# A change to a kernel

A Trainium2 kernel in Tile. Each change is traced through the code before it is run; then its result is given, and at the end why.

## The inputs

From the reference program:

~~~python
D_MODEL = 1024
BATCH = 1
SEQ = 2048
DEPTH = 2
GRID_W = 64
CTX_LEN = 256
EPS = 1e-6
ROPE_THETA = 10000.0
Q_BLOCK = 128
A_HEADS = 8
A_NOPE = 64
A_ROPE = 32
A_V = 64
A_QK = A_NOPE + A_ROPE
KV_LORA = 256
Q_LORA = 768
A_WIDTH = A_HEADS * A_V
B_HEADS = 4
B_DK = 64
B_DV = 128
B_KW = B_HEADS * B_DK
B_WIDTH = B_HEADS * B_DV
GATE_RANK = 16
GATE_TAU = 16.0
CHUNK = 64
C_HEADS = 16
C_HD = 64
C_WIDTH = C_HEADS * C_HD
WIN_ROWS = 8
WIN_COLS = 16
EVEN_SPLITS = (Q_LORA, KV_LORA, A_ROPE, A_WIDTH, B_KW, B_KW, B_WIDTH, 2 * GATE_RANK, B_WIDTH)
EVEN_IN = sum(EVEN_SPLITS)
ODD_IN = 4 * C_WIDTH
N_EVEN = (DEPTH + 1) // 2
N_ODD = DEPTH // 2
kernel_name = "hybrid_mla_gla_natten_prefix_dit"
_drawn_inputs = setup_inputs
def setup_inputs(seed: int = 0) -> dict:
    key = jax.random.key(seed)
    ks = jax.random.split(key, 23)
    D = D_MODEL
    def normal(i, shape, s=1.0):
        return s * jax.random.normal(ks[i], shape, jnp.float32)
    def gain(i, shape):
        return 1.0 + normal(i, shape, 0.05)
    return {
        "x": normal(0, (BATCH, SEQ, D)),
        "c": normal(1, (BATCH, D)),
        "ctx": normal(2, (BATCH, CTX_LEN, D)),
        "c_ctx": normal(3, (D,)),
        "norm_g": gain(4, (DEPTH, D)),
        "ada_w": normal(5, (DEPTH, D, 3 * D), 0.5 * D ** -0.5),
        "ada_b": normal(6, (DEPTH, 3 * D), 0.02),
        "ev_w_in": normal(7, (N_EVEN, D, EVEN_IN), D ** -0.5),
        "ev_q_norm": gain(8, (N_EVEN, Q_LORA)),
        "ev_w_uq": normal(9, (N_EVEN, Q_LORA, A_HEADS * A_QK), Q_LORA ** -0.5),
        "ev_kv_norm": gain(10, (N_EVEN, KV_LORA)),
        "ev_w_ukv": normal(11, (N_EVEN, KV_LORA, A_HEADS * (A_NOPE + A_V)), KV_LORA ** -0.5),
        "ev_q_gain": gain(12, (N_EVEN, A_QK)),
        "ev_k_gain": gain(13, (N_EVEN, A_QK)),
        "ev_gate_w": normal(14, (N_EVEN, 2, GATE_RANK, B_KW), GATE_RANK ** -0.5),
        "ev_gate_b": normal(15, (N_EVEN, 2, B_KW), 0.1),
        "ev_gla_norm": gain(16, (N_EVEN, B_WIDTH)),
        "ev_w_out": normal(17, (N_EVEN, A_WIDTH + B_WIDTH, D), (A_WIDTH + B_WIDTH) ** -0.5),
        "od_w_in": normal(18, (N_ODD, D, ODD_IN), D ** -0.5),
        "od_q_gain": gain(19, (N_ODD, C_HD)),
        "od_k_gain": gain(20, (N_ODD, C_HD)),
        "od_rpb": normal(21, (N_ODD, C_HEADS, 2 * WIN_ROWS - 1, 2 * WIN_COLS - 1), 0.1),
        "od_w_out": normal(22, (N_ODD, C_WIDTH, D), C_WIDTH ** -0.5),
    }
def setup_inputs(seed=0):
    import zlib
    import numpy as np
    out = dict(_drawn_inputs(seed))
    spreads = {}
    factors = {'ctx': 3.381,
     'norm_g': 4.144,
     'ada_b': 3.806,
     'ev_q_norm': 8.0,
     'ev_w_uq': 6.519,
     'ev_kv_norm': 8.0,
     'ev_q_gain': 8.0,
     'ev_k_gain': 8.0,
     'ev_gate_b': 8.0,
     'ev_gla_norm': 7.983,
     'od_q_gain': 8.0,
     'od_k_gain': 8.0,
     'od_rpb': 8.0}
    for name, (base, spread) in spreads.items():
        noise = np.random.default_rng([zlib.crc32(name.encode()), seed]).standard_normal(out[name].shape)
        drawn = base * np.exp(spread * noise) if base else spread * noise
        out[name] = jnp.asarray(drawn.astype(out[name].dtype))
    for name, factor in factors.items():
        out[name] = (out[name] * factor).astype(out[name].dtype)
    return out
~~~

## The kernel

This version passes the check below. Parts that the changes do not touch are left out, as marked.

~~~python
import numpy as np
from contextlib import ExitStack
import concourse.bacc as _bacc
import concourse.bass as bass
import concourse.tile as tile
from concourse import mybir
from concourse.bass_utils import run_bass_kernel_spmd
from concourse.masks import make_identity
F32 = mybir.dt.float32
F32R = mybir.dt.float32r
AF = mybir.ActivationFunctionType
ALU = mybir.AluOpType
AX = mybir.AxisListType
PSUM = bass.MemoryType.PSUM
P = 128
D = 1024
KD = D // P
SEQ = 2048
CTX = 256
T = SEQ + CTX
NT = T // P
NCT = CTX // P
EPS = 1e-6
A_HEADS, A_NOPE, A_ROPE, A_V = 8, 64, 32, 64
A_QK = A_NOPE + A_ROPE
Q_LORA, KV_LORA = 768, 256
# ... lines 27 to 37 left out
    n, w, _ = AXES[ax]
# ... lines 39 to 65 left out
class Kern:
    HALF = slice(0, 512), slice(512, D)
    def __init__(self, tc, nc, ins, scr):
        self.tc, self.nc, self.i, self.scr = tc, nc, ins, scr
        self.n = 0
        self.ahead, self.later, self.calls, self.chain = [], [], 0, None
    def pool(self, es, name, bufs=1, space=None, **kw):
# ... lines 73 to 75 left out
    def tl(self, pool, shape, tag, dt=F32, bufs=None):
        self.n += 1
        kw = {} if bufs is None else {"bufs": bufs}
        return pool.tile(shape, dt, tag=tag, name=f"{tag}_{self.n}", **kw)
    def act(self, out, in_, func=AF.Copy, **kw):
        return self.nc.scalar.activation(out, in_, func, **kw)
# ... lines 82 to 85 left out
    def mm3(self, out, lhs, rhs, ks, start=True, stop=True):
# ... lines 87 to 89 left out
        for j, k in enumerate(ks):
# ... lines 91 to 93 left out
    def mm3_steps(self, out, lhs, rhs, ks, start=True, stop=True):
# ... lines 95 to 97 left out
        for j, k in enumerate(ks):
# ... lines 99 to 101 left out
    def weave(self, main, side, ratio, lag, head=0):
        due, done, over = -float(head * ratio), [], 0.0
        while True:
            with ExitStack() as es:
                n = len(done) - lag - 1 + int(over)
                if n >= 0:
                    es.enter_context(self.tc.issue_after(done[min(n, len(done) - 1)].ins))
# ... lines 109 to 112 left out
            while due >= 1:
# ... lines 114 to 117 left out
                else:
                    done.append(r)
        for _ in side:
# ... lines 121 to 133 left out
    def turn(self, n):
        while n and self.later:
            if next(self.later[0], self) is self:
                self.later.pop(0)
            else:
                n -= 1
    def drain(self):
        while self.ahead:
# ... lines 142 to 150 stand in the diff
        for n, (t, j) in enumerate(cells):
            last["t", t] = last["j", j] = n
        tiles = list(dict.fromkeys(t for t, _ in cells))
        for t in tiles[: self.hbufs]:
            if t not in hT:
                hT[t] = prep(t)
        for n, (t, j) in enumerate(cells):
            yield from cell(t, j)
            if last["j", j] == n and done:
# ... lines 160 to 166 stand in the diff
        g = self.nc.gpsimd
        g.tensor_scalar(out=out, in0=in_, scalar1=mul, scalar2=add, op0=ALU.mult, op1=ALU.add)
        shp = list(out.shape)
        return g.tensor_tensor(out=out, in0=out, in1=self.mhalf[:, : shp[1]], op=ALU.pow)
    def consts(self, es):
# ... lines 172 to 178 left out
        self.mhalf = self.tl(cp, [P, 8], "mhalf")
        nc.gpsimd.memset(self.mhalf[:], -0.5)
        self.ng = self.tl(cp, [P, 2, KD], "ng")
        nc.sync.dma_start(self.ng[:], self.i["norm_g"])
        self.modA = [self.tl(cp, [P, KD, 2], f"modA{l}") for l in range(2)]
        self.modB = [self.tl(cp, [P, KD, 2], f"modB{l}") for l in range(2)]
# ... lines 185 to 188 left out
        self.act(th[:], cond[:], AF.Tanh, scale=0.5)
        nc.vector.scalar_tensor_tensor(out=th[:], in0=th[:], scalar=1.0, in1=cond[:], op0=ALU.add, op1=ALU.mult)
        nc.vector.tensor_scalar(out=self.condT[:], in0=th[:], scalar1=0.5, scalar2=None, op0=ALU.mult)
        self.pick = self.tl(cp, [P, 2, 2], "pick")
        nc.gpsimd.memset(self.pick[:], 0.0)
        for c in range(2):
# ... lines 195 to 200 stand in the diff
        nc.sync.dma_start(bias[:], self.i["ada_bc"])
        wide = self.tl(sp, [P, KD, 64], "cond64", bufs=1)
        nc.gpsimd.memset(wide[:], 0.0)
        nc.vector.tensor_copy(wide[:, :, :2], self.condT[:])
        sel = self.tl(sp, [P, 2], "adasel", bufs=1)
        nc.vector.tensor_tensor(out=sel[:], in0=self.ident[:, :2], in1=self.ident[:, 64:66], op=ALU.add)
        for n, b in enumerate((0, 2, 1, 3)):
# ... lines 208 to 222 left out
            if b < 2:
                nc.vector.tensor_tensor(out=self.modB[0][:, s, :], in0=p3, in1=col(bias[:, 0, s]), op=ALU.add)
            else:
                m = self.modA[0][:, s, :]
                nc.vector.tensor_tensor(out=m, in0=p3, in1=col(bias[:, 1, s]), op=ALU.add)
                nc.vector.scalar_tensor_tensor(out=m, in0=m, scalar=1.0, in1=col(self.ng[:, 0, s]), op0=ALU.add, op1=ALU.mult)
    def ada_steps(self, jobs, sp, pp, tag):
        nc = self.nc
        for l, b in jobs:
            acc = [self.tl(sp, [P, 512], f"adac{c}", bufs=1) for c in range(2)]
            for k in range(KD):
                w = self.tl(sp, [P, 512], "adaw", bufs=2)
                nc.sync.dma_start(w[:], self.i["ada_w"][l, :, b, k, :])
                for c, a in enumerate(acc):
# ... lines 237 to 243 left out
            for c, a in enumerate(acc):
# ... lines 245 to 247 left out
    def ada_row(self, l, b, ps, sp, pp, tag):
# ... lines 249 to 253 left out
        if b < 4:
# ... lines 255 to 259 left out
            if b < 2:
                nc.vector.tensor_copy(self.modB[l][:, k0 : k0 + 4, :], pt3)
            else:
                nc.vector.scalar_tensor_tensor(
                    out=self.modA[l][:, k0 : k0 + 4, :], in0=pt3, scalar=1.0,
                    in1=self.ng[:, l, k0 : k0 + 4].unsqueeze(2).to_broadcast([P, 4, 2]),
                    op0=ALU.add, op1=ALU.mult)
        else:
            nc.sync.dma_start(self.gates[l, :, (b - 4) * 512 : (b - 4) * 512 + 512], row[:])
# ... lines 269 to 307 stand in the diff
        hi = self.tl(sp, [P, KD, P], "hhi", F32R, bufs=self.hbufs)
        lo = self.tl(sp, [P, KD, P], "hlo", F32R, bufs=self.hbufs)
        self.act(hi[:], h)
        nc.vector.tensor_tensor(out=lo[:], in0=h, in1=hi[:], op=ALU.subtract)
# ... lines 312 to 314 left out
        for _ in self.split_steps(d, 0, *a, **kw):
            pass
        return d[0]
    def split_steps(self, dst, key, wp, src, K, cols, tag, step, rows=None, stage=None, place=None, after=None):
        nc = self.nc
        sp, bufs, width = stage or (self.prp, self.wbufs, cols)
        if place is None:
            place = [self.tl(wp, [P, K, cols], tag + z, F32R, bufs=1) for z in "hl"]
        hi, lo = dst[key] = place
        for k0 in range(0, K, step):
            s = slice(k0, min(k0 + step, K))
            for c0 in range(0, cols, width):
                c = slice(c0, c0 + width)
                w = self.tl(sp, [P, s.stop - k0, width], "wraw", bufs=bufs)
                self.wload = nc.sync.dma_start(w[:], src[:, s, c])
                if rows is None:
                    with self.tc.issue_after(after().ins) if after else ExitStack():
                        self.act(hi[:, s, c], w[:])
                        nc.vector.tensor_tensor(out=lo[:, s, c], in0=w[:], in1=hi[:, s, c], op=ALU.subtract)
                    continue
                for k in range(s.start, s.stop):
                    x, r = w[:, k - k0, :], rows[:, k : k + 1]
                    self.act(hi[:, k, c], x, AF.Copy, scale=r)
                    nc.vector.scalar_tensor_tensor(out=lo[:, k, c], in0=x, scalar=r, in1=hi[:, k, c],
                                                   op0=ALU.mult, op1=ALU.subtract)
            yield
    def even_latent(self, ws, wrest, kept):
        nc, tc = self.nc, self.tc
        self.QA, self.KA = [self.scr(n, (2, A_HEADS, A_NOPE, T), F32) for n in ("QA", "KA")]
        self.QC, self.KC = [self.scr(n, (A_HEADS, 2, A_ROPE, T), F32) for n in ("QC", "KC")]
        self.QM = self.scr("QM", (A_HEADS, T), F32)
        self.Vn = self.scr("Vn", (P, NT, 512), F32)
        self.Un = self.scr("Un", (NT, P, 1568), F32)
        with ExitStack() as es:
            pp = self.pool(es, "epA", bufs=2, space=PSUM, reuse_waits="tile")
            px = ("px", 2)
# ... lines 351 to 357 stand in the diff
                for k in range(0, KD, 4):
                    w = self.tl(st, [P, 4, 512], "adaw", bufs=8)
                    nc.sync.dma_start(w[:, :, :LAT_CHUNK], self.i["w_lat"][:, 0, k : k + 4])
                    for n in range(0, 4, 2):
                        q = slice(k + n, k + n + 2)
                        self.act(hi[:, q, :], w[:, n : n + 2, :LAT_CHUNK])
                        nc.vector.tensor_tensor(out=lo[:, q, :], in0=w[:, n : n + 2, :LAT_CHUNK], in1=hi[:, q, :], op=ALU.subtract)
            wp = self.pool(es, "ewA", side="left", reuse_waits="tile")
            sp = self.pool(es, "esA", bufs=2, side="left", reuse_waits="tile")
            hT[1] = self.prep(0, 1, self.i["xin"], pp, px)
# ... lines 368 to 376 left out
            wuq = self.split_w(ws, self.i["w_uq"], 6, 768, "WU", 1, rows=vec[:, 0:6])
            wkv = self.split_w(wp, self.i["w_ukv"], 2, 1024, "wkv", 1, rows=vec[:, 6:8])
# ... lines 379 to 382 left out
            def gemm(*ts):
                us = {}
                for j in range(3):
                    for t in ts:
                        hi, lo = hT[t]
# ... lines 388 to 394 left out
                for t in ts:
                    parts = hT.pop(t)
                    if t >= NT - self.hbufs:
                        kept[t] = parts
                    scaled(t, us[t])
            def scaled(t, u):
                ss = self.tl(sp, [P, 4], "ssl")
                sq = self.tl(sp, [P, 512], "sql", bufs=1)
                self.act(sq[:, :512], u[:, :512], AF.Square, accum_out=ss[:, 0:1])
                self.act(sq[:, :256], u[:, 512:768], AF.Square, accum_out=ss[:, 3:4])
                nc.gpsimd.tensor_tensor(out=ss[:, 0:1], in0=ss[:, 0:1], in1=ss[:, 3:4], op=ALU.add)
                self.act(sq[:, :256], u[:, 768:1024], AF.Square, accum_out=ss[:, 1:2])
                self.act(sq[:, :32], u[:, 1024:], AF.Square, accum_out=ss[:, 2:3])
                self.rpow(ss[:, 0:1], ss[:, 0:1], 1.0 / Q_LORA, EPS)
                self.rpow(ss[:, 1:2], ss[:, 1:2], 1.0 / KV_LORA, EPS)
                nc.vector.tensor_scalar(out=u[:, :768], in0=u[:, :768], scalar1=ss[:, 0:1], scalar2=None, op0=ALU.mult)
                nc.vector.tensor_scalar(out=u[:, 768:1024], in0=u[:, 768:1024], scalar1=ss[:, 1:2], scalar2=None, op0=ALU.mult)
                lat[t] = (u, ss)
            def rope(out, src, z, t, heads):
                j = t - NCT
# ... lines 415 to 417 left out
                g.tensor_tensor(out=x[:], in0=src, in1=bc(gr[:, z, :]), op=ALU.mult)
# ... lines 419 to 426 left out
            def up(t):
                u, ss = lat.pop(t)
                lh = self.tl(sp, [P, 8, P], "lth", F32R, bufs=1)
                ll = self.tl(sp, [P, 8, P], "ltl", F32R, bufs=1)
                for g in range(2):
# ... lines 432 to 437 left out
                    nc.vector.tensor_tensor(out=ll[:, s, :], in0=ps[:], in1=lh[:, s, :], op=ALU.subtract)
# ... lines 439 to 458 left out
                if t >= NCT:
# ... lines 460 to 462 left out
                sq = self.tl(sp, [P, Q_LORA], "sql", bufs=1)
                sq3 = sq[:].rearrange("p (h d) -> p h d", h=8)
                self.act(sq3, qn[:], AF.Square)
                nc.vector.tensor_reduce(out=sk[:, 0, :], in_=sq3, axis=AX.X, op=ALU.add)
                self.rpow(sk[:, 0, :], sk[:, 0, :], 1.0 / A_QK, EPS)
                nc.vector.tensor_tensor(out=qn[:], in0=qn[:], in1=sk[:, 0, :].unsqueeze(2).to_broadcast([P, 8, A_QK]), op=ALU.mult)
                sq = self.tl(sp, [P, Q_LORA], "sql", bufs=1)
                sq3 = sq[:, :512].rearrange("p (h d) -> p h d", h=8)
                self.act(sq3, kn[:, :, :64], AF.Square)
                nc.vector.tensor_reduce(out=sk[:, 1, :], in_=sq3, axis=AX.X, op=ALU.add)
                nc.vector.tensor_scalar(out=sk[:, 1, :], in0=sk[:, 1, :], scalar1=ss[:, 2:3], scalar2=None, op0=ALU.add)
                self.rpow(sk[:, 1, :], sk[:, 1, :], 1.0 / A_QK, EPS)
# ... lines 475 to 477 left out
                if t >= NCT:
                    rope(qn[:, :, 64:], qn[:, :, 64:], 0, t, A_HEADS)
                nat[t] = (qn, kn)
            def fin(t):
                qn, kn = nat.pop(t)
                for z, (src, da, dc) in enumerate(((qn, self.QA, self.QC), (kn, self.KA, self.KC))):
                    col = 2 * z + (0 if t < NCT else 1)
                    for h2 in range(2):
                        ps = self.tl(pp, [P, 4, P], "tp")
                        for j in range(4):
                            nc.tensor.transpose(ps[:A_QK, j, :], src[:, h2 * 4 + j, :], self.ident[:])
# ... lines 489 to 499 left out
            def first(t, j):
# ... lines 501 to 529 left out
    def rest_steps(self, dst, j, wp, tag):
        o, w = sum(self.REST[:j]), self.REST[j]
        src = self.i["w_rest"][:, KD * o : KD * (o + w)].rearrange("p (k c) -> p k c", k=KD)
        return self.split_steps(dst, j, wp, src, KD, w, tag, 2)
    def even_rest(self, ws, win, hT):
        nc = self.nc
        self.zaT = self.scr("zaT", (4, P, T), F32)
        self.x1 = self.scr("x1", (T, D), F32)
        with ExitStack() as es:
# ... lines 539 to 542 left out
            def cell(t, j):
# ... lines 544 to 562 left out
                elif j == 1:
                    st = nc.gpsimd.dma_start(self.Un[t, :, 1056:], u[:])
# ... lines 565 to 568 left out
            cells = self.cells(list(range(NT))[::-1], (2, 3, 4, 0, 1), lambda t, j: j not in (2, 3) or t < NT - 2)
# ... lines 570 to 601 left out
    def gla(self, gp, gs, g1, gd, pp, tag, spare):
        nc = self.nc
        g = nc.gpsimd
        H = 4
# ... lines 606 to 624 left out
        low, us, logs, tiles, turned, scores, rows = {}, {}, {}, {}, {}, {}, {}
# ... lines 626 to 685 left out
        def turn(c):
            qt, kt = tiles[c][2:]
            qT = self.tl(gs, [P, H, P], "gqT")
            kT = self.tl(g1, [P, H, P], "gkT", bufs=1)
            for dst, src, sc in ((qT, qt, 0.125), (kT, kt, 1.0)):
                ps = bank()
                for h in range(H):
                    self.woven = nc.tensor.transpose(ps[:, h * P : h * P + P], src[:, h * P : h * P + P], self.ident[:])
                self.act(dst[:].rearrange("p h t -> p (h t)"), ps[:], AF.Copy, scale=sc)
            nc.sync.dma_start(self.gQ[c], qT[:].rearrange("p h t -> p (h t)"))
            turned[c] = qT, kT
# ... lines 697 to 755 left out
        def squares(c):
            oi = rows[c][1]
            sq = self.tl(gs, [P, 512], "ge")
            ss = self.tl(gs, [P, H], "gss")
# ... lines 760 to 763 left out
        def gated(c):
            _, oi, zb, ss, _ = rows[c]
# ... lines 766 to 836 left out
    def finish(self, av, dacc, zt, dst, w, ap, pp, tag, lnp=None, bufs=(1, 2), out=None):
        nc = self.nc
        den = self.tl(pp, [P, 512], tag[0], bufs=tag[1])
        for h in range(2):
            parts = dacc[h] if isinstance(dacc[h], list) else [dacc[h]]
# ... lines 842 to 854 left out
    def even_attention(self, ap, pp, side):
# ... lines 856 to 864 left out
        K, L, V = {}, {}, {}
        dma = lambda out, in_: nc.sync.dma_start(out.bitcast(F32), in_)
        def parts(j, p):
            return ((0, W // 2), (W // 2, W)) if j + p == 0 else ((0, W),)
# ... lines 869 to 894 left out
        def queries(j, nb):
# ... lines 896 to 903 left out
            for i in range(2):
                last = dma(q[i * 64 + 32 : i * 64 + 33, 3, :w], self.QM[2 * j + i : 2 * j + i + 1, qs])
# ... lines 906 to 908 left out
        def tail(j, nb, n, kt, pts):
# ... lines 910 to 964 left out
        for j in range(4):
# ... lines 966 to 978 left out
            for nb, (q0, w, kts) in enumerate(blocks):
                if nb in early:
                    Q = early.pop(nb)
                else:
                    Q, last = queries(j, nb)
# ... lines 984 to 988 left out
                first = None
                for n, kt in enumerate(kts):
# ... lines 991 to 1000 left out
                    if n == 0:
                        first = pts
# ... lines 1003 to 1022 left out
        for _ in side:
# ... lines 1024 to 1091 left out
        hi, lo = place
# ... lines 1093 to 1103 left out
    def project_steps(self, hi, lo, x, g, w, bank, y, dst, ks=range(KD), split=KD):
        nc = self.nc
        ps, runs = {}, [(n, 0, split) for n in range(2)] + [(n, split, KD) for n in range(2)] if split < KD else [(n, 0, KD) for n in range(2)]
# ... lines 1107 to 1136 left out
        lo, hi = slice(0, self.H4), slice(self.H4, KD)
# ... lines 1138 to 1147 left out
    def seven(self, h, w, U, V, W, copy, result):
# ... lines 1149 to 1162 left out
        self.done = result(W, s1, 0, 0)
        yield
        prod(U, part(h["B"], 0), w["T3"], False)
        self.done = result(U, s5, 1, 1)
        yield
        prod(V, h["S4"], w["B22"], False)
        self.done = result(V, u2, 0, 1)
        yield
        prod(U, part(h["B"], 1), w["T4"], False)
        self.done = result(U, None, 1, 0)
# ... lines 1173 to 1182 left out
    def even_output(self, w, sp, pp, pre, win, hT, ws):
        nc, h4, ld, prp = self.nc, self.H4, pre["ld"], self.prp
        PLAIN = 4
        gates = [self.tl(sp, [P, D], "gate0", bufs=1), self.tl(prp, [P, D], "x", bufs=1)]
        for c, g in enumerate(gates):
# ... lines 1188 to 1190 left out
        parts = lambda: [self.tl(sp, [P, KD, P], "pr" + c, F32R)[:] for c in "hl"]
        plain = lambda k0, n: [[x[:, 0, :] for x in w[k, n]] for k in range(k0, k0 + h4)]
        w7 = {"B11": plain(0, 0), "B21": plain(h4, 0), "B22": plain(h4, 1), "T4": plain(0, 1)}
        def weights7():
            raw = [self.tl(ws[0], [P, h4, D], "w0" + z, bufs=1) for z in "hl"]
            for k in range(h4):
                for n, x in enumerate(raw):
                    nc.sync.dma_start(x[:, k, :], self.i["w_out0"][:, n * h4 + k, :])
            yield
            t1 = [[self.tl(prp, [P, 2, 512], "h" + z, F32R, bufs=2) for _ in range(2)] for z in ("hi", "lo")]
# ... lines 1201 to 1206 left out
            late.extend((raw[1][:, k, self.HALF[0]], w7["T4"][k]) for k in range(h4))
        late, sums = [], weights7()
        for t in range(PLAIN):
            if t in pre:
                hi, lo = pre.pop(t)
            else:
                hi, lo = parts()
# ... lines 1214 to 1216 left out
            for n, _ in enumerate(self.project_steps(hi, lo, None, gates[1 if t < NCT else 0], w, bank, y, self.x1[t * P : t * P + P, :])):
                if t and n % 5 == 4:
                    next(sums, None)
        for _ in sums:
            pass
        s4 = self.tl(ld, [P, KD, P], "prh", F32R, bufs=1)
        h7 = {"A": [self.tl(ld, [P, KD, P], "px", F32R)[:] for _ in range(2)], "S": parts(), "B": parts(),
              "S4": [s4[:, :h4, :], s4[:, h4:, :]]}
        scratch = self.tl(prp, [P, KD, P], "x", bufs=1)
# ... lines 1226 to 1232 left out
        def result(t):
            def f(ps, x, row, n):
                x, done = self.pair_result(ps, x, gates[0][:, self.HALF[n]], y)
                nc.gpsimd.dma_start(self.x1[(t + row) * P : (t + row) * P + P, self.HALF[n]], x[:], accum_op=ALU.add)
                return done
# ... lines 1238 to 1244 left out
        ahead = self.od_steps(win, 2, ws, lambda: self.done)
        for t in range(PLAIN, NT - 2, 2):
# ... lines 1247 to 1250 left out
            for n, _ in enumerate(self.seven(h7, w7, U[:], bank()[:], bank()[:], copy, result(t))):
                if not end:
                    with self.tc.issue_after(self.done.ins):
# ... lines 1254 to 1257 left out
                elif n == 1:
                    back = [self.tl(ld, [P, KD, P], "px")[:].rearrange("p k t -> p (k t)") for _ in range(2)]
                    for k in range(h4):
                        nc.sync.dma_start(back[k // 2][:, self.HALF[k % 2]], self.i["w_out0"][:, k, self.HALF[1]])
                    hT[0] = self.prep(1, 0, self.x1, pp, ("pj", 4))
        for _ in ahead:
            pass
        ahead = self.od_steps(win, 3, ws, lambda: self.done)
        for t in range(NT - 2, NT):
            hi, lo = parts()
            self.act(hi, (r := self.project_load(self.RT, t, ld))[:])
            self.done = nc.vector.tensor_tensor(out=lo, in0=r[:], in1=hi, op=ALU.subtract)
            if t == NT - 2:
                for k in range(h4):
                    self.project_split(back[k // 2][:, self.HALF[k % 2]], *w7["T4"][k])
            for n, _ in enumerate(self.project_steps(hi, lo, None, gates[0], w, bank, y, self.x1[t * P : t * P + P, :],
# ... lines 1274 to 1276 left out
                if n == 3 and t == NT - 1:
                    hT[1] = self.prep(1, 1, self.x1, pp, ("pj", 4))
    OD_PLACE = {2: 0, 3: 1, 0: 2, 1: 3, 4: 0, 5: 1, 6: 2, 7: 3}
    def od_steps(self, dst, j, ws, after=None):
        n = self.OD_PLACE[j]
        return self.split_steps(dst, j, ws[n // 2], self.i["w_od"][:, j], KD, 512, f"w{n}", 1, after=after)
    def odd_qk(self, ws, win, hT):
        nc = self.nc
        self.V1c = self.scr("V1c", (2, P, NCT, 512), F32)
        self.V1 = self.scr("V1", (2, SEQ, 512), F32)
        self.Q1 = self.scr("Q1", (2, 8, P, SEQ), F32)
        self.K1 = self.scr("K1", (8, P, T), F32)
        self.K1t = self.scr("K1t", (8, 2, P, T), F32)
        with ExitStack() as es:
            sp = self.pool(es, "osA", bufs=2, side="left", reuse_waits="tile")
            pp = self.pool(es, "opA", bufs=2, space=PSUM, reuse_waits="tile")
            qkg = self.tl(sp, [P, 2], "oqkg", bufs=1)
            nc.sync.dma_start(qkg[:], self.i["od_gain"])
# ... lines 1295 to 1301 stand in the diff
                steps = self.mm3_steps(ps[:], (lambda k: hi[:, k, :], lambda k: lo[:, k, :]),
                                       (lambda k: wh[:, k, :], lambda k: wl[:, k, :]), range(KD))
                for n, _ in enumerate(steps):
                    if n == 5 and pend and (len(pend) > 1 or j == 4):
# ... lines 1306 to 1326 stand in the diff
                for i in range(4):
                    nc.tensor.transpose(ps[:, i, :], n[:, i * P : i * P + P], self.ident[:])
                hi = self.tl(sp, [P, 4, P], "oqh", F32R)
                self.act(hi[:], ps[:], AF.Copy, scale=qkg[:, z : z + 1])
# ... lines 1331 to 1333 left out
                if z == 0 or t < NCT:
                    lo = self.tl(sp, [P, 4, P], "oql", F32R)
                    nc.vector.scalar_tensor_tensor(out=lo[:], in0=ps[:], scalar=qkg[:, z : z + 1], in1=hi[:],
                                                   op0=ALU.mult, op1=ALU.subtract)
                    if z == 0:
                        for part, tt in enumerate((hi, lo)):
                            nc.sync.dma_start(self.Q1[part][j0 : j0 + 4, :, (t - NCT) * P : (t - NCT) * P + P].rearrange("j p t -> p j t"),
# ... lines 1341 to 1344 left out
                g, r0 = divmod(2 * (t - NCT), 8)
# ... lines 1346 to 1348 left out
                for r in range(2):
                    oh, ol = (x[:].rearrange("p i (c b r) -> p i r c b", c=4, r=8)[:, :, r0 + r] for x in kt[j])
                    self.act(oh, view(ps, 2)[:, :, r], AF.Copy, scale=qkg[:, z : z + 1])
                    nc.vector.scalar_tensor_tensor(out=ol, in0=view(ps, 2)[:, :, r], scalar=qkg[:, z : z + 1],
                                                   in1=view(hi, 2)[:, :, r], op0=ALU.mult, op1=ALU.subtract)
                if r0 == 6:
                    store_k(kt.pop(j), j0, CTX + g * 512, 512)
            def store_k(parts, j0, o, w):
                for u, x in enumerate(parts):
                    for i in range(2):
                        nc.gpsimd.dma_start(self.K1t[j0 : j0 + 4, i, u * 64 : u * 64 + 64, o : o + w].rearrange("j d t -> d j t"),
# ... lines 1360 to 1368 stand in the diff
        self.act(out.rearrange("d (c r b) -> d r c b", c=4, r=8), in_.rearrange("d (r c b) -> d r c b", r=8, c=4))
    def store_v(self, t, f, v):
        if t < NCT:
            self.nc.gpsimd.dma_start(self.V1c[f, :, t, :], v[:])
            return
        g, a = divmod(2 * (t - NCT), 8)
        for r in range(2):
            self.nc.gpsimd.dma_start(self.V1[f].rearrange("(q a) d -> a q d", a=8)[a + r, g * 64 : g * 64 + 64, :], v[r * 64 : r * 64 + 64])
    def odd_vz(self, ws, win, hT):
        nc = self.nc
        self.z1 = self.scr("z1", (KD, P, SEQ), F32)
        self.M1 = self.scr("M1", (16, SEQ), F32)
        NR, NC = (len(b) for b in BLOCKS["q"])
        with ExitStack() as es:
# ... lines 1383 to 1387 left out
            def cell(t, j):
                hi, lo = hT[t]
                wh, wl = win[j]
                ps = self.tl(pp, [P, 512], "gm")
                yield from self.mm3_steps(ps[:], (lambda k: hi[:, k, :], lambda k: lo[:, k, :]),
                                          (lambda k: wh[:, k, :], lambda k: wl[:, k, :]), range(KD))
                n = self.tl(sp, [P, 512], "ovz", bufs=3)
# ... lines 1395 to 1404 stand in the diff
                    nc.tensor.transpose(pt[:, i, :], n[:, i * P : i * P + P], self.ident[:])
                z = self.tl(sp, [P, 4, P], "ozt", bufs=1)
                self.act(z[:], pt[:])
                o = (t - NCT) * P
                st = nc.scalar.dma_start(self.z1[(j - 6) * 4 : (j - 6) * 4 + 4, :, o : o + P].rearrange("j p t -> p j t"), z[:])
                if j == 7:
                    with self.tc.issue_after(st.ins):
                        nc.scalar.dma_start(self.out[o : o + P, :], self.x1[CTX + o : CTX + o + P, :])
# ... lines 1413 to 1416 left out
            def row(h, mc):
# ... lines 1418 to 1420 left out
                self.act(r[:16], pt[:16, :P], AF.Copy, scale=-1.0)
# ... lines 1422 to 1424 left out
            def maxes():
                for h in range(16):
# ... lines 1427 to 1437 left out
                    for R in range(16):
# ... lines 1439 to 1457 left out
                        for ro, ri, rn in pieces("q", 0, g, r0, nr):
                            for co, ci, cn in pieces("q", 1, c, c0, w):
                                s = ps[:, ro : ro + rn, co : co + cn]
                                nc.vector.tensor_tensor_reduce(out=s, in0=s, in1=tb[:, ri : ri + rn, ci : ci + cn], scale=1.0,
                                                               scalar=-3e38, op0=ALU.add, op1=ALU.max, accum_out=m[:, R, n : n + 1])
                                n += 1
                        yield mm
                        if R == 5 and h:
                            row(*turn)
                    mc = self.tl(mp, [P, 16], "mc", bufs=1)
# ... lines 1468 to 1474 stand in the diff
        nc = self.nc
        self.RT1 = self.scr("RT1", (KD, P, SEQ), F32)
        NR, NC = (len(b) for b in BLOCKS["k"])
        with ExitStack() as es:
# ... lines 1479 to 1487 left out
            bank = lambda: self.tl(pp, [P, 512], "st", bufs=4)
# ... lines 1489 to 1510 left out
            def values(j):
                V = self.tl(vp[j % 2], [P, NT, P], "ov", bufs=1)
                f, c = j // 4, slice(j % 4 * P, j % 4 * P + P)
                self.load(V[:, NCT:, :], self.V1[f].rearrange("(n p) d -> p n d", p=P)[:, :, c])
                return V
            def values_ctx(j, V):
                f, c = j // 4, slice(j % 4 * P, j % 4 * P + P)
                self.load(V[:, :NCT, :], self.V1c[f, :, :, c])
            def tables(j):
                tabs = [self.tl(tp[j % 2], [P, NR, NC], f"tab{i}", bufs=1) for i in range(2)]
                for i, tb in enumerate(tabs):
# ... lines 1522 to 1539 left out
            def sum_ctx(n, pts, j, acc):
                if n // 2 not in acc:
                    acc[n // 2] = self.tl(rp, [P, 2, 16, 64], f"oacc{n // 2}", bufs=1)
                for i, a in enumerate(sums(acc, n)):
# ... lines 1544 to 1548 left out
            def tail(n, pts, j, V, O, acc):
                g, c = divmod(n, 4)
                (r0, nr), (c0, w) = rect("k", g, c)
                done = {7: [0], 11: [1], 15: [2, 3]}.get(n, [])
                for bb in range(r0 // 8, (r0 + nr - 1) // 8 + 1):
                    a0, a1 = max(r0, bb * 8), min(r0 + nr, bb * 8 + 8)
                    for i in range(2):
                        mm = nc.tensor.matmul(O[bb][i * 64 : i * 64 + 64, a0 - bb * 8 : a1 - bb * 8, c0 : c0 + w],
                                              V[:, NCT + n, i * 64 : i * 64 + 64], pts[:, i, a0 - r0 : a1 - r0, :],
                                              start=False, stop=bb in done, skip_group_check=True)
# ... lines 1559 to 1562 left out
                late.extend([1 if (bb, j) == (0, 7) else 2, bb, j, O, acc] for bb in done)
                return mm
            def finish_block(bb, j, O, acc):
                return self.finish(O.pop(bb)[:].rearrange("p r c -> p (r c)"), sums(acc, bb), None,
                                   self.RT1[j, :, bb * 512 : bb * 512 + 512], 512, fp, pp, ("st", 4), lp, (2, 3),
                                   nc.sync if (j, bb) == (7, 0) else nc.gpsimd)
            def weights():
                for k in range(KD):
                    if k == 0:
                        pl = [self.tl(left, [P, D], f"wo0{z}", F32R, bufs=1)[:] for z in "hl"]
                    elif k < 5:
                        q = qtile(8, k % 2, (k + 1) // 2)
                        pl = q[:, :D], q[:, D:]
                    elif k == 5:
                        v = self.tl(vp[0], [P, NT, P], "ov", F32R, bufs=1)[:].rearrange("p t d -> p (t d)")
                        pl = v[:, :D], v[:, D : 2 * D]
                    elif k == 6:
                        pl = [self.tl(tp[0], [P, NR, NC], f"tab{i}", F32R, bufs=1)[:].rearrange("p r c -> p (r c)")[:, :D] for i in range(2)]
# ... lines 1581 to 1589 left out
                    raw[k] = exps([P, D])
# ... lines 1591 to 1599 left out
            def rows(tile, RT, o, ks):
# ... lines 1601 to 1616 left out
            all_k, most, last = slice(0, KD), slice(0, KD - 1), slice(KD - 1, KD)
# ... lines 1618 to 1628 left out
            for j in range(8):
                OA[j] = {}, {}
                for s, (kind, n) in enumerate(steps):
# ... lines 1632 to 1650 left out
                    for i in range(2):
# ... lines 1652 to 1668 left out
                        for ro, ri, rn in pieces("k", 0, g, r0_, nr):
                            for co, ci, cn in pieces("k", 1, c, c0, w):
                                d = slice(ro, ro + rn), slice(co, co + cn)
                                bias = nc.vector.tensor_tensor(out=pt[:, d[0], d[1]], in0=ps[:, d[0], d[1]],
# ... lines 1673 to 1707 left out
                    if j == 7 and n in (14, 15):
                        if n == 14:
                            banks = [lambda: self.tl(pp, [P, 512], "o", bufs=4), bank]
                            first = self.project_steps(hi0, lo0, None, gate, wout, lambda: banks.pop(0)(), lambda: self.tl(fp, [P, 512], "rc", bufs=3),
# ... lines 1712 to 1728 left out
            def parts(t, r):
                both = self.tl(rp, [P, 2, 16, 64], f"oacc{(t + 1) % 2}", F32R, bufs=1)
                hi, lo = [both[:, i].rearrange("p r c -> p (r c)").rearrange("p (k t) -> p k t", k=KD) for i in range(2)]
                self.project_split(r[:], hi, lo)
                return hi, lo
# ... lines 1734 to 1799 left out
            def result(t, res):
                def f(ps, x, row, n):
                    add = x is None and res
                    x, done = self.pair_result(ps, x, gate[:, self.HALF[n]], y)
# ... lines 1804 to 1836 left out
    def build(self, es, out):
        self.out = out
        self.consts(es)
        with ExitStack() as e0:
            self.prep_pool(e0, "prp0", "right", 2, 2)
            ws = self.pool(e0, "ewS", side="left", reuse_waits="tile")
            win, hT = {}, {}
            self.even_latent(ws, win, hT)
            self.even_rest(ws, win, hT)
        with ExitStack() as e1:
            win, hT = {}, {}
# ... lines 1848 to 1851 left out
def layout(I):
# ... lines 1853 to 1881 left out
    parts = [r[:, :, :512], r[:, :, 1568:], r[:, :, 512:864], r[:, :, 864:1216], r[:, :, 1216:1568]]
# ... lines 1883 to 1899 left out
    for kind in "kq":
        off, bad = [], []
        for ax, (_, w, u) in enumerate(AXES):
# ... lines 1903 to 1909 left out
        if kind == "k":
            o["rpb_k"] = f(tab.transpose(0, 3, 1, 2, 4).reshape(16, P, -1))
            rows, cols = np.tile(bad[0], (16, 1)), np.repeat(bad[1], 8, 0)
            o["maskk"] = f(np.minimum(rows[:, :, None], cols[:, None, :]).reshape(P, -1))
        else:
            o["rpb_q"] = f(tab.transpose(0, 1, 3, 2, 4).reshape(16, P, -1))
            rows, cols = np.repeat(bad[0], 16, 0), np.tile(bad[1], (8, 1))
            o["maskq"] = f(np.concatenate([rows, cols], 1))
    return o
def kernel(**inputs):
# ... lines 1920 to 1923 left out
    with tile.TileContext(nc, schedule_with_timeline_sim=True) as tc:
        scr = lambda name, shape, dt: nc.dram_tensor(name, shape, dt, kind="Internal").ap()
# ... lines 1926 to 1929 left out
~~~

## The check

Each version is built for the chip and then run in the instruction-level simulator with its race detector on. The run must end, and the outputs must be finite and agree with the reference within bounds. A version can fail by a data race, a semaphore race, a deadlock, NaN or inf, wrong values, a read of memory that it has not written, or a refusal by the build. The simulator fills memory that was never written with NaN and refuses most reads of bytes that still belong to an earlier tile. Tile gives a tile its slot at its first write; tiles of one tag take their slots in the order in which the code first writes them, while other ready work may be reordered; a deadlock over slots is found when the kernel is built.

## Change 1, to the kernel above

~~~diff
--- before.py
+++ after.py
@@ -142,9 +142,9 @@
             for _ in self.ahead.pop(0):
                 pass
     @staticmethod
-    def cells(tiles, js, keep=lambda t, j: True, head=2):
+    def cells(tiles, js, keep=lambda t, j: True, head=2, tail=2):
         n = len(tiles)
-        groups = [tiles[:head]] + [[t] for t in tiles[head : n - 2]] + [tiles[n - 2 :]]
+        groups = [tiles[:head]] + [[t] for t in tiles[head : n - tail]] + [tiles[n - tail :]]
         return [(t, j) for g in groups for j in js for t in g if keep(t, j)]
     def stream(self, cells, hT, cell, prep, done=None):
         last = {}
@@ -160,7 +160,7 @@
                 done(j)
             if last["t", t] == n:
                 i = tiles.index(t) + self.hbufs
-                if i < len(tiles):
+                if i < len(tiles) and tiles[i] not in hT:
                     del hT[t]
                     hT[tiles[i]] = prep(tiles[i])
     def rpow(self, out, in_, mul, add):
@@ -195,6 +195,7 @@
             nc.gpsimd.memset(self.pick[:, c, c : c + 1], 1.0)
         self.gates = self.scr("gates", (2, 2, D), F32)
         self.H = self.scr("H", (2, NT, P, D), F32)
+        self.HL = self.scr("HL", (2, P, D), F32)
     def ada_first(self, sp, pp, tags):
         nc = self.nc
         bias = self.tl(sp, [P, 2, KD], "adabc", bufs=1)
@@ -269,39 +270,59 @@
     def prep_pool(self, es, name, side, bufs, wbufs):
         self.prp = self.pool(es, name, bufs=2, side=side, reuse_waits="tile")
         self.hbufs, self.wbufs = bufs, wbufs
-    def prep(self, l, t, src, pp, tag):
-        return self.modulate(l, t, *self.transposed(t, src, pp, tag))
-    def transposed(self, t, src, pp, tag, xp=None):
+    def prep(self, l, t, src, pp, tag, last=None):
+        parts = None if l else self.parts()
+        return self.modulate(l, t, *self.transposed(t, src, pp, tag, None, parts), last)
+    def parts(self):
+        return [self.tl(self.prp, [P, KD, P], "h" + z, F32R, bufs=self.hbufs) for z in ("hi", "lo")]
+    def transposed(self, t, src, pp, tag, xp, parts):
         nc, sp = self.nc, self.prp
         pool, tg = xp or (sp, "x")
         x = self.tl(pool, [P, D], tg, bufs=1 if tg == "x" else None)
         self.xload = nc.sync.dma_start(x[:], src[t * P : t * P + P, :])
         ss = self.tl(sp, [P, 2], "ssx")
         ps = [self.tl(pp, [P, 4, P], tag[0], bufs=tag[1]) for _ in range(2)]
-        for g in range(2):
-            self.act(ps[g][:].rearrange("p k t -> p (k t)"), x[:, self.HALF[g]], AF.Square, accum_out=ss[:, g : g + 1])
-        nc.gpsimd.tensor_scalar(out=ss[:, 1:2], in0=ss[:, 0:1], scalar1=ss[:, 1:2], scalar2=EPS * D, op0=ALU.add, op1=ALU.add)
-        nc.gpsimd.tensor_tensor(out=ss[:, 1:2], in0=ss[:, 1:2], in1=self.mhalf[:, :1], op=ALU.pow)
-        nc.vector.tensor_scalar(out=x[:], in0=x[:], scalar1=ss[:, 1:2], scalar2=D ** 0.5, op0=ALU.mult, op1=ALU.mult)
+        if parts:
+            self.act(parts[1][:].rearrange("p k t -> p (k t)"), x[:], AF.Square, accum_out=ss[:, 0:1])
+            self.rpow(ss[:, 1:2], ss[:, 0:1], 1.0 / D, EPS)
+            nc.vector.tensor_scalar(out=x[:], in0=x[:], scalar1=ss[:, 1:2], scalar2=None, op0=ALU.mult)
+        else:
+            for g in range(2):
+                self.act(ps[g][:].rearrange("p k t -> p (k t)"), x[:, self.HALF[g]], AF.Square, accum_out=ss[:, g : g + 1])
+            nc.gpsimd.tensor_scalar(out=ss[:, 1:2], in0=ss[:, 0:1], scalar1=ss[:, 1:2], scalar2=EPS * D, op0=ALU.add, op1=ALU.add)
+            nc.gpsimd.tensor_tensor(out=ss[:, 1:2], in0=ss[:, 1:2], in1=self.mhalf[:, :1], op=ALU.pow)
+            nc.vector.tensor_scalar(out=x[:], in0=x[:], scalar1=ss[:, 1:2], scalar2=D ** 0.5, op0=ALU.mult, op1=ALU.mult)
         for k in range(KD):
             nc.tensor.transpose(ps[k // 4][:, k % 4, :], x[:, k * P : k * P + P], self.ident[:])
-        return x, ps
-    def modulate(self, l, t, x, ps):
+        return x, ps, parts
+    def modulate(self, l, t, x, ps, parts, last=None):
         nc = self.nc
-        hi, lo = [self.tl(self.prp, [P, KD, P], "h" + z, F32R, bufs=self.hbufs) for z in ("hi", "lo")]
+        hi, lo = last or parts or self.parts()
+        if last:
+            lo = self.tl(self.prp, [P, D], "x", F32R, bufs=1)[:].rearrange("p (k t) -> p k t", k=KD)
         c = 1 if t < NCT else 0
         h = x[:].rearrange("p (k t) -> p k t", k=KD)
         for g in range(2):
-            for k in range(g * 4, g * 4 + 4):
-                self.act(h[:, k, :], ps[g][:, k % 4, :], AF.Identity, scale=self.modA[l][:, k, c : c + 1],
-                         bias=self.modB[l][:, k, c : c + 1])
             s = slice(g * 4, g * 4 + 4)
-            nc.vector.tensor_copy(hi[:, s, :], h[:, s, :])
-            nc.vector.tensor_tensor(out=lo[:, s, :], in0=h[:, s, :], in1=hi[:, s, :], op=ALU.subtract)
-        nc.scalar.dma_start(self.H[l, t], x[:])
+            half = ps[g][:] if last else h[:, s, :]
+            for k in range(4):
+                b = g * 4 + k
+                self.act(half[:, k, :], ps[g][:, k, :], AF.Identity, scale=self.modA[l][:, b, c : c + 1], bias=self.modB[l][:, b, c : c + 1])
+            nc.vector.tensor_copy(hi[:, s, :], half)
+            nc.vector.tensor_tensor(out=lo[:, s, :], in0=half, in1=hi[:, s, :], op=ALU.subtract)
+        if last:
+            for n, y in enumerate((hi, lo)):
+                nc.scalar.dma_start(self.HL[n], y.rearrange("p k t -> p (k t)").bitcast(F32))
+        elif l == 0 or t < NT - 3:
+            nc.scalar.dma_start(self.H[l, t], x[:])
         return hi, lo
     def reload(self, l, t):
         nc, sp = self.nc, self.prp
+        if (l, t) == (1, NT - 1):
+            parts = self.parts()
+            for n, y in enumerate(parts):
+                nc.sync.dma_start(y[:].rearrange("p k t -> p (k t)").bitcast(F32), self.HL[n])
+            return parts
         x = self.tl(sp, [P, D], "x", bufs=1)
         nc.sync.dma_start(x[:], self.H[l, t])
         h = x[:].rearrange("p (k t) -> p k t", k=KD)
@@ -351,7 +372,7 @@
             hT, lat, nat, win = {}, {}, {}, {}
             with ExitStack() as es2:
                 st = self.pool(es2, "adaS", side="left", reuse_waits="tile")
-                rows = self.transposed(0, self.i["xin"], pp, px, (st, "x"))
+                rows = self.transposed(0, self.i["xin"], pp, px, (st, "x"), self.parts())
                 self.ada_first(st, pp, ("gm", "up"))
                 hT[0] = self.modulate(0, 0, *rows)
                 hi, lo = win[0] = [self.tl(ws, [P, KD, LAT_CHUNK], "W0" + z, F32R, bufs=1) for z in "hl"]
@@ -1295,7 +1316,10 @@
             nc.vector.tensor_scalar(out=qkg[:, 0:1], in0=qkg[:, 0:1], scalar1=0.125, scalar2=None, op0=ALU.mult)
             self.later += [self.od_steps(win, j, ws, lambda: self.done) for j in (0, 1)]
             pend, kt = [], {}
+            prep = lambda t, last=None: self.prep(1, t, self.x1, pp, ("px", 2), last)
             def cell(t, j):
+                if (t, j) == (NT - 3, 3):
+                    hT[NT - 1] = prep(NT - 1, [self.tl(sp, [P, KD, P], "hx", F32R, bufs=1)[:], None])
                 hi, lo = hT[t]
                 wh, wl = win[j]
                 ps = self.tl(pp, [P, 8, 64], "gm", bufs=3)
@@ -1306,21 +1330,21 @@
                         fin(*pend.pop(0))
                     yield
                 if j == 4:
-                    n = self.tl(sp, [P, 512], "onat", bufs=4)
+                    n = self.tl(sp, [P, 512], "onat", bufs=3)
                     self.done = self.act(n[:], ps[:].rearrange("p h d -> p (h d)"))
                     self.store_v(t, 0, n)
-                    self.turn(3)
+                    self.turn(2)
                     return
-                sq = self.tl(sp, [P, 512], "osq")
+                sq = self.tl(sp, [P, 512], "osq", bufs=1)
                 self.act(sq[:], ps[:].rearrange("p h d -> p (h d)"), AF.Square)
                 ss = self.tl(sp, [P, 8], "oss", bufs=4)
                 nc.vector.tensor_reduce(out=ss[:], in_=sq[:].rearrange("p (h d) -> p h d", h=8), axis=AX.X, op=ALU.add)
                 self.rpow(ss[:], ss[:], 1.0 / 64, EPS)
-                n = self.tl(sp, [P, 512], "onat", bufs=4)
+                n = self.tl(sp, [P, 512], "onat", bufs=3)
                 self.done = nc.vector.tensor_tensor(out=n[:].rearrange("p (h d) -> p h d", h=8), in0=ps[:],
                                         in1=ss[:].unsqueeze(2).to_broadcast([P, 8, 64]), op=ALU.mult)
                 pend.append((t, j, n))
-                self.turn(3)
+                self.turn(3 if t < 4 else 2)
             def fin(t, j, n):
                 z = j // 2
                 ps = self.tl(pp, [P, 4, P], "tp")
@@ -1360,9 +1384,11 @@
                                             x[i * 64 : i * 64 + 64].bitcast(F32))
             nxt = {2: 4, 3: 5, 0: 6, 1: 7}
             done = lambda j: j in nxt and self.later.append(self.od_steps(win, nxt[j], ws, lambda: self.done))
-            cells = self.cells(list(range(NT)), (2, 3, 0, 1), lambda t, j: j > 1 or t >= NCT, 1) + [(NT - 2, 4), (NT - 1, 4)]
-            for _ in self.stream(cells, hT, cell, lambda t: self.prep(1, t, self.x1, pp, ("px", 2)), done):
+            cells = self.cells(list(range(NT - 3)), (2, 3, 0, 1), lambda t, j: j > 1 or t >= NCT, 1, 0)
+            cells += [(t, j) for t in range(NT - 3, NT) for j in (2, 3)] + [(t, j) for j in (0, 1, 4) for t in range(NT - 3, NT)]
+            for _ in self.stream(cells, hT, cell, prep, done):
                 pass
+            del hT[NT - 1]
             while pend:
                 fin(*pend.pop(0))
     def by_tile(self, out, in_):
@@ -1395,10 +1421,10 @@
                 if j < 6:
                     self.done = self.act(n[:], ps[:])
                     self.store_v(t, j - 4, n)
-                    self.turn(3)
+                    self.turn(2)
                     return
                 self.done = self.last_tanh = self.act(n[:], ps[:], AF.Tanh, scale=0.5)
-                self.turn(3)
+                self.turn(2)
                 nc.vector.scalar_tensor_tensor(out=n[:], in0=n[:], scalar=1.0, in1=ps[:], op0=ALU.add, op1=ALU.mult)
                 pt = self.tl(pp, [P, 4, P], "tp", bufs=1)
                 for i in range(4):
@@ -1468,7 +1494,8 @@
                     nc.vector.tensor_reduce(out=mc[:], in_=m[:], axis=AX.X, op=ALU.max)
                     turn = (h, mc)
                 row(*turn)
-            cells = self.cells(list(range(NT))[::-1], (4, 5, 6, 7), lambda t, j: (j > 4 or t < NT - 2) and (j < 6 or t >= NCT))
+            first = [NT - 3, NT - 2, NT - 1]
+            cells = self.cells(first + list(range(NT - 3))[::-1], (4, 5, 6, 7), lambda t, j: (j > 4 or t < NT - 3) and (j < 6 or t >= NCT))
             gemms = self.stream(cells, hT, cell, lambda t: self.reload(1, t))
             self.weave(gemms, maxes(), 0.57, 15)
     def odd_attention(self, out, right, left, wout):
~~~

### Trace

1. The hunks in diff order.
- `cells`: gains `tail=2`, which sets the size of the last group.
- `stream`: a refill is skipped if `tiles[i]` is already in `hT`.
- `consts`: new DRAM scratch `HL` (2, P, D).
- `prep`, `parts`, `transposed`, `modulate`: for l=0 the Square scratch is the `hlo` tile. `last` mode modulates in PSUM, keeps hi in `hx` and lo in a second tile of tag `x`, and stores both to `HL`. The `H` store is dropped for l=1, t>=15.
- `reload`: (1,17) comes from `HL`.
- `even_latent`: passes `self.parts()`.
- `odd_qk`: tile 17 is prepared at cell (15,3). `onat` goes from 4 to 3 buffers, `osq` from 2 to 1, and `turn(3)` becomes `turn(2)` except where t<4. The cell list is new, and `del hT[NT - 1]` is added.
- `odd_vz`: `turn(3)` becomes `turn(2)`, and the tile order is 15, 16, 17, 14..0.

2. l=0 statistics. `self.act(parts[1]..., AF.Square, accum_out=ss[:, 0:1])` fills the 1024 columns of `hlo`, an SBUF tile with 8*128 columns. `rpow(ss[:, 1:2], ss[:, 0:1], 1.0 / D, EPS)` gives (sum/D+EPS)^-0.5, so multiplying x by it equals the other branch's D^0.5*(sum+EPS*D)^-0.5. `lo` overwrites the scratch later, after `ss` is formed, and Tile orders that write after the earlier one. GpSimd touches only SBUF here. The arithmetic agrees.

3. `last` mode operands. The activation reads and writes `ps[g]`, PSUM fp32 in place, on ScalarE. `tensor_copy` reads PSUM once. The subtract has one PSUM input (`half`) and one SBUF input (`hi`), within the Trainium skill's PSUM limit of one PSUM tensor input per VectorE instruction. All PSUM writes are 4 bytes wide. Every operand is legal.

4. Slot of tag `x`, one buffer. At cell (15,3) tile 16's x has no `H` store, so its last readers are the `modulate` instructions. Tile 17's x is loaded, scaled and transposed; after the transposes nothing reads it, because `half` is `ps[g]`. `lo` then takes the slot at its subtract. Can another `x` tile be asked for while `lo` is live? (15,4) ends tile 15 with i=17, and `tiles[i] not in hT` is false, so no prep happens. For tiles 16 and 17 i is 18 or more. No slot cycle follows.

5. Space and `onat`. `hx` adds 4 KiB, `onat` gives back 2 KiB and `osq` 2 KiB, so the total does not grow. `pend` pops at n==5 once it holds two entries, leaving at most one before the new append, so three buffers suffice.

6. Handover to `odd_vz`. The `hbufs` of the odd part is in left-out lines; `even_output` prepares `hT[0]` and `hT[1]`, which fits 2. After `del hT[NT - 1]`, `hT` holds 15 and 16, the first two in the new order. When 15 ends, 17 is read from `HL`, written under that name in `modulate`; when 16 ends, `H[1,14]` is read, and 14 < 15, so it was stored. `H[1,16]` and `H[1,15]` are never read. All reloads have a writer.

7. Does the reduced `turn` still deliver each weight before its first matmul? `od_steps` calls `split_steps(..., KD, 512, f"w{n}", 1, ...)`: K=8, step 1, so 8 yields, each after writing one k slice. `turn(n)` advances n yields and pops a finished generator at no cost. A weight is therefore complete only after 8 counted turns.

8. win[0] and win[1], first trips. Cells (0,2),(0,3),(1,2),(1,3),(2,2),(2,3) precede (2,0); with t<4 each turns 3, giving 18 against 16 needed. These two are ready, and the surplus is lost because `later` is then empty.

9. The tail of `odd_qk`. The order is (15,2),(15,3),(16,2),(16,3),(17,2),(17,3), then j=0, j=1 and j=4 for 15..17. `done(2)` runs after (17,2), the last j=2 cell, and appends win[4].
- (17,3): 2 turns, 2 in all; win[5] is appended afterwards.
- Three j=0 cells: 6, total 8, so win[4] is complete; win[6] is appended.
- Three j=1 cells: 6, total 14; win[7] is appended.
- (15,4) reads win[4], already complete. Three j=4 cells: 6, total 20.
At the end win[5] is complete (16) and win[6] has 4 of 8 slices. The unchanged text gave 3 turns to each of (16,3),(17,3) and two cells each for j=0,1,4, hence 24.

10. The head of `odd_vz`. `cells` has head=2, so the first group is [15,16] with js (4,5,6,7). j=4 is dropped by `t < NT - 3`. The order is (15,5),(16,5),(15,6),(16,6),(15,7),(16,7).
- (15,5): win[5] complete. (15,5) and (16,5) turn 2 each, total 24, so win[6] is just complete.
- (15,6): win[6] complete. (15,6) and (16,6) turn 2 each, total 28.
- (15,7): win[4..7] need 32 turns. Only 28 have run, so win[7] has slices k=0..3 written and k=4..7 not.
The old version had 24+12=36 at this place, four to spare.

11. What happens at (15,7)? `wh, wl = win[j]` succeeds, since the key was set at the first step. `mm3_steps(..., range(KD))` then emits matmuls over all eight k before this cell's own `self.turn(2)`. Slices 4..7 of tiles `w3h` and `w3l` are written only by later steps, so program order has the read ahead of the write. Tile derives dependencies from access history, so those later writes become write-after-read; no order makes them precede the matmul. OD_PLACE gives win[7] the place of win[1] (both 3), so the bytes still hold win[1]'s slices, another tile's data.

12. Could something else advance `later`? The printed cell bodies hold the only visible `self.turn` calls. Left out are odd_vz's setup (1383-1387), parts of `maxes` and parts of `weave`; a draining call there cannot be excluded, but no printed line shows one. The shortfall of exactly four slices stands on the printed lines.

13. Remaining places. For t >= NCT the `K1t` stores are gated by `r0 == 6`; the t order within each j is still ascending, so `kt[j]` fills 14, 15, 16, 17 in turn. The `HL` store and its reload are one DRAM tensor tracked by Tile.

14. Weighing. The one fault found is deterministic: at (15,7) the stationary or moving operand from win[7], k=4..7, is read before any write to that tile's slices. No cycle and no illegal operand precede it. The simulator is expected to refuse that read as memory unwritten or belonging to win[1]; wrong values would be the second possibility if it slipped past.

Verdict before the run: it reads memory that it has not written, or goes out of bounds (chance of passing: 8 in 100).

### Result

The version read memory that it had not written, or went out of bounds.

~~~text
RuntimeError: Attempt to read data for sbuf tensor w3h_4086_23847 (id: 2249) accessed memory that's potentially conflicting with
  - w3h_3467_19953 (line 79, 
~~~

## Trying a fix

Steps 10 and 11 found this: `w3h_4086` is win[7]'s high part, and `w3h_3467`, which the cut message names as the conflict, fits win[1]'s in the same place. The repair must supply 32 turns before (15,7); the three j=4 cells of `odd_qk` follow win[1]'s last use.

~~~diff
--- before.py
+++ after.py
@@ -1334,5 +1334,5 @@
                     self.done = self.act(n[:], ps[:].rearrange("p h d -> p (h d)"))
                     self.store_v(t, 0, n)
-                    self.turn(2)
+                    self.turn(4)
                     return
                 sq = self.tl(sp, [P, 512], "osq", bufs=1)
~~~

The three j=4 cells now give 12 turns, so `odd_qk` ends at 26 instead of 20. The count is 30 before (15,6), which needs 24, and 34 before (15,7), which needs 32. The first two slices of win[7] are now written inside `odd_qk`, after (17,1) has used win[1], so no slot cycle arises. No tile is added. A second fault behind the first, in the `HL` path or in left-out lines, remains possible. Chance of passing: 86 in 100.

The patched version passed the check.

The run confirms that four turns in each j=4 cell close the shortfall and that the `HL` path behind it holds in the simulator; the patched version was not run on a chip. The patch cures the order. It gives up the lighter side work in those three cells, now above the original three turns. Another place is the pair of `self.turn(2)` lines in `odd_vz`: three turns there reach exactly 32 by count, untested.

## Why change 1 failed

The code's own rule decides: writes issued after a read cannot supply it. Tile keeps that program order, so the later slices of `win[7]` wait for the read instead of feeding it. Before the change, three turns per cell brought the count at this place to 24+12 = 36, against 32 needed. A chip would multiply by `win[1]`'s stale slices.

The trace in hindsight. Step 10 decided it, on the counts of steps 7 and 9. The recounts of 18, 20, 24 and 28 hold, as does 36 for the original kernel. Step 11's claim about the bytes is borne out. Step 6 rested on the unprinted `hbufs` of the odd part, and step 12 on unprinted lines that might have drained `later`; the result settles the latter, since nothing had finished `win[7]` in time. The patched version keeps the `HL` handover, the `x` slot reuse and the three `onat` buffers of steps 4 to 6, so those did not fail.

To carry over. When a change lowers how far a side generator advances per cell, or reorders the cells, count its yields from the append to the first cell that reads its result, and compare them with the slices that cell reads.
